# A change to a kernel

A Trainium2 kernel in raw Bass. Each change is traced through the code before it is run; then its result is given, and at the end why.

## The inputs

From the reference program:

~~~python
D_MODEL = 1024
BATCH = 1
SEQ = 512
DEPTH = 1
DEC_BATCH = 1
DEC_SEQ = 1024
PAST_LEN = 128
N_HEADS_ATTN = 8
QK_NOPE_DIM = 64
QK_ROPE_DIM = 32
V_HEAD_DIM = 64
Q_LORA_RANK = 256
KV_LORA_RANK = 128
ROPE_THETA = 10000.0
Q_BLOCK = 128
D_ATTN = N_HEADS_ATTN * V_HEAD_DIM
N_HEADS_SSD = 8
SSD_HEAD_DIM = 64
D_SSD = N_HEADS_SSD * SSD_HEAD_DIM
SSD_GROUPS = 2
D_STATE = 64
D_CONV = 5
CHUNK = 128
CONV_DIM = D_SSD + 2 * SSD_GROUPS * D_STATE
D_MIX = D_ATTN + D_SSD
D_IN_PROJ = Q_LORA_RANK + KV_LORA_RANK + QK_ROPE_DIM + D_SSD + CONV_DIM + 2 * N_HEADS_SSD
N_EXPERTS = 16
CAPACITY_FACTOR = 2
D_EXPERT = 2048
N_MOD = 6
EPS = 1e-6
kernel_name = 'hymba_mla_ssd_ec_moe_encoder'
_drawn_inputs = setup_inputs
def setup_inputs(seed: int = 0) -> dict:
    key = jax.random.key(seed)
    ks = jax.random.split(key, 32)
    f32 = jnp.float32
    nrm = lambda k, shape, sc: jax.random.normal(k, shape, f32) * sc
    gain = lambda k, shape: 1.0 + 0.05 * jax.random.normal(k, shape, f32)
    L = DEPTH
    dt0 = jnp.exp(jax.random.uniform(ks[14], (L, 2, N_HEADS_SSD), f32, math.log(1e-3), math.log(1e-1)))
    return {
        'x_prompt': nrm(ks[0], (BATCH, SEQ, D_MODEL), 1.0),
        'x_sample': nrm(ks[1], (DEC_BATCH, DEC_SEQ, D_MODEL), 1.0),
        'c_prompt': nrm(ks[2], (BATCH, D_MODEL), 1.0),
        'c_sample': nrm(ks[3], (DEC_BATCH, D_MODEL), 1.0),
        'w_ada': nrm(ks[4], (L, D_MODEL, N_MOD * D_MODEL), 0.5 * D_MODEL ** -0.5),
        'b_ada': nrm(ks[5], (L, N_MOD * D_MODEL), 0.01),
        'norm1_w': gain(ks[6], (L, D_MODEL)),
        'w_in': nrm(ks[7], (L, D_MODEL, D_IN_PROJ), D_MODEL ** -0.5),
        'q_norm_w': gain(ks[8], (L, Q_LORA_RANK)),
        'w_uq': nrm(ks[9], (L, Q_LORA_RANK, N_HEADS_ATTN * (QK_NOPE_DIM + QK_ROPE_DIM)), Q_LORA_RANK ** -0.5),
        'kv_norm_w': gain(ks[10], (L, KV_LORA_RANK)),
        'w_ukv': nrm(ks[11], (L, KV_LORA_RANK, N_HEADS_ATTN * (QK_NOPE_DIM + V_HEAD_DIM)), KV_LORA_RANK ** -0.5),
        'attn_norm_w': gain(ks[12], (L, D_ATTN)),
        'conv_w': nrm(ks[13], (L, D_CONV, CONV_DIM), D_CONV ** -0.5),
        'conv_b': nrm(ks[15], (L, CONV_DIM), 0.01),
        'a_log': jnp.log(jax.random.uniform(ks[16], (L, 2, N_HEADS_SSD), f32, 1.0, 16.0)),
        'dt_bias': dt0 + jnp.log(-jnp.expm1(-dt0)),
        'd_skip': gain(ks[17], (L, N_HEADS_SSD)),
        'ssd_norm_w': gain(ks[18], (L, D_SSD)),
        'w_out': nrm(ks[19], (L, D_MIX, D_MODEL), D_MIX ** -0.5),
        'norm2_w': gain(ks[20], (L, D_MODEL)),
        'w_router': nrm(ks[21], (L, D_MODEL, N_EXPERTS), D_MODEL ** -0.5),
        'w_gate': nrm(ks[22], (L, N_EXPERTS, D_MODEL, D_EXPERT), D_MODEL ** -0.5),
        'w_up': nrm(ks[23], (L, N_EXPERTS, D_MODEL, D_EXPERT), D_MODEL ** -0.5),
        'w_down': nrm(ks[24], (L, N_EXPERTS, D_EXPERT, D_MODEL), D_EXPERT ** -0.5),
        'final_norm_w': gain(ks[25], (D_MODEL,)),
    }
def setup_inputs(seed=0):
    import zlib
    import numpy as np
    out = dict(_drawn_inputs(seed))
    spreads = {}
    factors = {'b_ada': 3.719,
     'norm1_w': 3.203,
     'q_norm_w': 8.0,
     'kv_norm_w': 4.241,
     'attn_norm_w': 5.35,
     'conv_b': 8.0,
     'd_skip': 148.817,
     'ssd_norm_w': 4.385,
     'norm2_w': 5.853}
    for name, (base, spread) in spreads.items():
        noise = np.random.default_rng([zlib.crc32(name.encode()), seed]).standard_normal(out[name].shape)
        drawn = base * np.exp(spread * noise) if base else spread * noise
        out[name] = __import__('jax').numpy.asarray(drawn.astype(out[name].dtype))
    for name, factor in factors.items():
        out[name] = (out[name] * factor).astype(out[name].dtype)
    return out
~~~

## The kernel

This version passes the check below. Parts that the changes do not touch are left out, as marked.

~~~python
from contextlib import ExitStack
import concourse.bass as bass
from concourse import mybir
ALU = mybir.AluOpType
ACT = mybir.ActivationFunctionType
AX_X = mybir.AxisListType.X
F32 = mybir.dt.float32
U32 = mybir.dt.uint32
F32R = mybir.dt.float32r
P = 128
D = 1024
KD = D // P
T_OF = (512, 1024)
NT = sum(T_OF) // P
TILES = ((0, 4), (4, 12))
NH, DN, DR, DV = 8, 64, 32, 64
DQK = DN + DR
QL, KVL = 256, 128
NS, HP, DS = 8, 64, 64
# ... lines 20 to 27 left out
CAP = (64, 128)
# ... lines 29 to 50 left out
        for n, (ahead, step) in enumerate(phases):
# ... lines 52 to 55 left out
def request_pipeline(eng, phases):
# ... lines 57 to 59 left out
        for ahead, step in phases:
            if 0 <= t + ahead < n:
                step(first + t + ahead, t + ahead, (t + ahead) % 2)
    lo = (1 - least) // 2
# ... lines 64 to 76 left out
class Order:
    def __init__(self, eng, sem, base=0):
        self.eng, self.sem, self.base, self.n = eng, sem, base, 0
    def link(self, ins):
        self.n += 1
        ins.then_inc(self.sem, 1)
        self.eng.wait_ge(self.sem, self.base + self.n)
class Core:
    def __init__(self, nc, ctx, io):
        self.nc, self.ctx, self.io = nc, ctx, io
        self.banks = ctx.enter_context(nc.psum_tensor("banks", [P, 8 * 512], F32))
        self.ps = [self.banks[:, 512 * i:512 * i + 512] for i in range(8)]
        self.masks = self.sbuf("masks", [P, 6, P])
        self.cols = self.sbuf("cols", [P, NCOL])
# ... lines 91 to 104 left out
        self.sems, self.kept, self.spent = {}, {}, []
        self.ident = self.masks[:, M_ID, :]
    def sbuf(self, name, shape, dtype=F32):
        return self.ctx.enter_context(self.nc.sbuf_tensor(name, shape, dtype))
    def small(self, name, shape, dtype=F32):
        return self.stage.enter_context(self.nc.sbuf_tensor(name, shape, dtype))
    def once(self, name, shape, dtype=F32):
# ... lines 112 to 117 stand in the diff
        return self.sems[name]
    def release(self):
# ... lines 120 to 133 left out
        return self.nc.dram_tensor(name, shape, F32, kind="Internal").ap()
# ... lines 135 to 137 left out
    def at(self, start, *dims):
        n = 1
        for d in dims:
            n *= d
        for t, size in self.parts:
            if start < size:
                break
            start -= size
        assert start + n <= size, (start, n, size)
        v = t[:, start:start + n]
        names = ["a", "b", "c", "d"][:len(dims)]
        if len(dims) == 1:
            return v
        return v.rearrange(f"p ({' '.join(names)}) -> p {' '.join(names)}", **dict(zip(names, dims)))
ARENA = 44032
A_KT, A_WUQ, A_V = 0, 8192, 9728
A_KN, A_JUNKM, A_MIXT = 13824, 15360, 15872
A_QN, A_CN, A_CT2, A_ROT = 17920, 19456, 20224, 20992
A_REC, A_CBDT, A_QT = 21504, 25472, 27520
A_KROT, A_MODT, A_E = 29568, 29824, 29952
A_LATER = 31168
A_SLAB = A_NAT = A_LATER
A_P, A_PT, A_O, A_Y, A_OT = 35264, 37312, 39360, 41408, 43456
# ... lines 161 to 184 left out
L_DT, L_Z, L_X = NAT, NAT + 16, NAT + 16 + DSSD
# ... lines 186 to 189 left out
F_FULL = 12096
# ... lines 191 to 197 left out
def rope(eng, link, out1, out2, x1, x2, cos, sin, t):
    eng.tensor_tensor(t[0], x1, cos, ALU.mult)
    eng.tensor_tensor(t[1], x2, sin, ALU.mult)
    eng.tensor_tensor(t[2], x2, cos, ALU.mult)
# ... lines 202 to 207 stand in the diff
                 core.scanned[:, 0:hi - lo - 1, :]).then_inc(core.sem(f"ssd_sb_out{r}"), 16)
class EarlyKeys:
    def __init__(self, core, F):
        A, E, sem = core.lasting, core.early, core.sem
        self.core, self.nc, self.sem = core, core.nc, sem
        self.lat = E.at(E_NAT, TILES[0][1], NAT - QL)
        self.wukv, self.cq = E.at(E_WUKV, NH * (DN + DV)), E.at(E_CQ, QL)
        self.junk, self.cT = F.at(F_KJUNK, 768), F.at(F_KT4, 4, P)
        self.ss, self.ln, self.rstd = (F.at(F_KSS + 8 * n, 8) for n in range(3))
        self.kT, self.wuq, self.v = A.at(A_KT, NH, 1024), A.at(A_WUQ, 2, NH * DQK), A.at(A_V, 8, NH, DV)
        self.kn = [A.at(A_KN + 768 * j, NH, DQK) for j in range(2)]
        self.qn, self.cqT, self.qT = A.at(A_QN, NH, DQK), A.at(A_CT2, 3, P), A.at(A_QT, NH, P)
        self.krot = [[A.at(A_KROT + 64 * t + 16 * i, 16) for i in range(4)] for t in range(4)]
        self.qrot = [A.at(A_ROT + P * i, NH, 16) for i in range(4)]
        self.kv_order, self.kv_rstd, self.cn_done, self.turned, self.cT_done, self.kv_mm = (
            sem(n) for n in ("kv_act_order", "kv_rstd", "ckv_normed", "ckv_turned", "ckvT_done", "kv_mm"))
        self.rot_order, self.kn_done, self.v_done, self.k_turned, self.kT_done = (
            sem(n) for n in ("k_rot_order", "kn_done", "v_done", "k_turned", "kT_done"))
        self.q_order, self.q_rstd, self.cq_normed, self.cq_turned, self.cqT_done, self.q_mm, self.q_copied = (
            sem(n) for n in ("q_act_order", "q_rstd", "cq_normed", "cq_turned", "cqT_done", "q_mm", "q_copied"))
        self.rope_order, self.q_roped, self.q_turned, self.qT_done = (
            sem(n) for n in ("att_rope_order", "q_roped", "q_turned", "qT_done"))
# ... lines 230 to 233 left out
        self.kv = core.banks[:, 512:1536].rearrange("p (h e) -> p h e", h=NH)
        self.q_bank = core.ps[0]
    def load_latents(self, sp):
        core, sem, E = self.core, self.sem, self.core.early
        lo, hi = TILES[0]
# ... lines 239 to 245 left out
        core, sem = self.core, self.sem
# ... lines 247 to 252 left out
    def steps(self, dve):
        nc, kept = self.nc, self.core.kept
        high, low = kept["steps_high"], kept["steps_low"]
# ... lines 256 to 260 left out
    def terms(self, pool, turns, d):
        core, kept = self.core, self.core.kept
        if d == 0:
            wait_apart(pool, self.steps_done, 1, turns)
        for part, steps in enumerate((kept["steps_high"][:].bitcast(F32), kept["steps_low"][:])):
            ins = self.nc.gpsimd.tensor_tensor(
# ... lines 267 to 269 left out
    def spread_dt(self, pool, d):
        ins = self.nc.gpsimd.tensor_tensor(
# ... lines 272 to 297 left out
        nc.scalar.activation(self.cq, self.cq, ACT.Copy, scale=self.rstd[:, 4:5]).then_inc(self.cq_normed, 1)
    def turn_c(self, pe):
        core, nc = self.core, self.nc
# ... lines 301 to 310 left out
        core, nc = self.core, self.nc
# ... lines 312 to 321 left out
        core, nc = self.core, self.nc
# ... lines 323 to 329 left out
        for half in range(2):
# ... lines 331 to 341 left out
        core, eng = self.core, self.nc.gpsimd
        order, rot, kn = Order(pool, self.rot_order, t), self.krot[t], self.kn[t % 2]
# ... lines 344 to 346 left out
        spread = [r.unsqueeze(1).broadcast_to([P, NH, 16]) for r in rot]
# ... lines 348 to 354 left out
        core, nc = self.core, self.nc
# ... lines 356 to 369 left out
        h0, h1 = ((0, 5), (5, 8))[part]
# ... lines 371 to 381 left out
        h0, h1 = ((0, 5), (5, 8))[part]
# ... lines 383 to 387 left out
        order = Order(pool, self.rope_order)
        cos, sin = (self.core.rope[:, 0, s:s + 1, :].broadcast_to([P, NH, 16]) for s in range(2))
        x1, x2 = self.qn[:, :, DN:DN + 16], self.qn[:, :, DN + 16:]
        rope(self.nc.gpsimd, order.link, x1, x2, x1, x2, cos, sin, self.qrot).then_inc(self.q_roped, 1)
    def turn_q(self, pe, part):
        if part:
            pe.wait_ge(self.qT_done, 1)
        else:
            pe.wait_ge(self.q_roped, 1)
        for h in range(4):
            mm = self.nc.tensor.transpose(self.q_bank[0:DQK, h * P:(h + 1) * P], self.qn[:, 4 * part + h, :], self.core.ident)
        mm.then_inc(self.q_turned, 1)
# ... lines 400 to 404 left out
    nc, io, sem = core.nc, core.io, core.sem
# ... lines 406 to 408 left out
    full, junk = [A.at(F_FULL, KD, P), *(E.at(E_FULL, KD, P) for _ in range(NT - 1))], E.at(E_FULL, D)
# ... lines 410 to 436 left out
    heads = lambda t: t.rearrange("p (h e) -> p h e", h=NS)
# ... lines 438 to 445 left out
        sem(n) for n in ("xn_turned", "h_full_act", "h_full_dve", "h_high", "h_low"))
# ... lines 447 to 452 left out
        sem(n) for n in ("conv_silu", "b_groups", "x_turned", "cb_mm", "x_nat", "cb_out", "x_weighted", "state_mm", "state_scan"))
# ... lines 454 to 476 left out
    core.scanned = sb
# ... lines 478 to 1215 left out
            early.rope_k(pool, 3, turns)
# ... lines 1217 to 1225 stand in the diff
    rot = [A.at(A_KROT + 16 * i, 16) for i in range(4)]
    ss, ln, rstd = (core.small(f"kv_{n}", [P, 2]) for n in ("ss", "ln", "rstd"))
    junk = A.at(A_KROT + 64, P)
# ... lines 1229 to 1234 stand in the diff
        return nat[:, bass.ds(g, 1), lo:hi].rearrange("p o c -> p (o c)")
    first = TILES[1][0]
    def act_steps(act):
        def stats(g, i, j):
            nc.scalar.activation(junk, latent(g, 0, KVL), ACT.Square,
                                 accum_out=ss[:, j:j + 1]).then_inc(order_a, 1)
# ... lines 1241 to 1245 left out
        def turned_c(g, i, j):
            act.wait_ge(turned, g + 1)
            nc.scalar.activation(cT[j][:, 2, :], core.ps[0][:, 0:P], ACT.Copy,
                                 scale=core.col("kv_norm")).then_inc(cT_done, 1)
        return stats, turned_c
    def on_act(act):
        stats, turned_c = act_steps(act)
# ... lines 1253 to 1265 stand in the diff
            dve.wait_ge(rstd_done, g + 1)
# ... lines 1267 to 1269 left out
    def on_dve(dve):
        norm = dve_steps(dve)
        def take_kv(g, i, j):
            order = Order(dve, rot_order, g)
# ... lines 1274 to 1300 stand in the diff
        pe.wait_ge(sem("w_ukv_in"), 16)
        turn_c = pe_steps(pe)
        def expand(g, i, j):
            pe.wait_ge(cT_done, g + 1)
# ... lines 1305 to 1308 left out
        def turn_k(g, i, j):
            pe.wait_ge(kn_done, g + 1)
# ... lines 1311 to 1319 stand in the diff
            act.wait_ge(sem("kv_in1"), 16)
# ... lines 1321 to 1330 left out
Q_STATS, Q_TURN, Q_MM0, Q_MM1, Q_ROPE, Q_T0, Q_T1 = range(7)
def mixers(core, A, r, own_keys, ahead):
    nc, io, sem = core.nc, core.io, core.sem
    lo, hi = TILES[r]
# ... lines 1335 to 1337 left out
    half = nkt // 2
    kT = A.at(A_KT, NH, 1024)
    wuq = A.at(A_WUQ, 2, NH * DQK)
    v = A.at(A_V, 8, NH, DV)
    prob = [A.at(A_P + 1024 * b, 1024) for b in range(2)]
# ... lines 1343 to 1349 stand in the diff
    cT = [A.at(A_CT2 + 384 * j, 3, P) for j in range(2)]
    rot = [A.at(A_ROT + P * i, NH, 16) for i in range(4)]
    junk = A.at(A_JUNKM, 512)
# ... lines 1353 to 1364 left out
    q_ss, q_ln, q_rstd, o_ss, o_ln, o_rstd, top, bias, s_ss, s_ln, s_rstd = (
# ... lines 1366 to 1368 left out
    inv = core.once("att_inv", [P, 2, NH])
    heads = lambda t: t.rearrange("p (h e) -> p h e", h=NS)
    cq_in, tile_in, mix_out = ([sem(f"{n}{j}") for j in range(2)] for n in ("cq_in", "ssd_tile_in", "mix_stored"))
    q_rstd_done, cq_normed, cq_turned, cqT_done, q_mm, q_copied, q_roped, q_turned, qT_done = (
        sem(n) for n in ("q_rstd", "cq_normed", "cq_turned", "cqT_done", "q_mm", "q_copied", "q_roped", "q_turned", "qT_done"))
    scored, topped, biased, exped, p_turned, pT_act, pT_dve = (
        sem(n) for n in ("scored", "topped", "biased", "exped", "p_turned", "pT_act", "pT_dve"))
    valued, oT_copied, o_back, o_done, o_rstd_done, o_normed, o_turned, o_mixed = (
        sem(n) for n in ("valued", "oT_copied", "o_back", "o_done", "o_rstd", "o_normed", "o_turned", "o_mixed"))
    act_order, o_order, rope_order, inv_done = sem("q_act_order"), sem("att_o_order"), sem("att_rope_order"), sem("att_inv")
    terms_f, terms_b, seg_mm, e_done, m_done, dt_spread, cbdt_order, xd_done = (
        sem(n) for n in ("terms_f", "terms_b", "seg_mm", "seg_exp", "m_done", "dt_spread", "cb_dt_order", "xd_done"))
    off_mm, off_done, diag_mm, y_order, gated, y_sq, s_rstd_done, y_normed, y_turned, y_mixed = (
        sem(n) for n in ("off_mm", "off_done", "diag_mm", "y_order", "y_gated", "y_sumsq", "y_rstd", "y_normed", "y_turned", "y_mixed"))
    steps_high, steps_done = sem("triangles_and_steps_high"), sem("steps_split")
    pool_turns, dve_turns = sem("mix_pool_turns"), sem("mix_dve_turns")
    b_pT, b_oT, b_x, b_y = core.ps[4:8]
# ... lines 1386 to 1389 left out
        sem(n) for n in ("late_slab_in", "late_rows_mm", "late_rows_out", "late_turned", "late_cols"))
# ... lines 1391 to 1404 left out
    def after(i, more):
        return more or r == 0, i + 1 if more else 0
    def early(g):
# ... lines 1408 to 1413 stand in the diff
            if not (isinstance(g, int) and g < 2):
                sp.wait_ge(cq_normed, g - 1)
            sp.dma_start(cq[j], core.nat[bass.ds(g, 1), :, 0:QL].rearrange("o p c -> p (o c)")).then_inc(cq_in[j], 16)
        def load_tile(g, j):
            if not (isinstance(g, int) and g < 2):
                sp.wait_ge(gated, g - 1)
            sp.dma_start(tile[j], core.ssd_in[bass.ds(g, 1)].rearrange("o p c -> p (o c)")).then_inc(tile_in[j], 16)
# ... lines 1421 to 1459 left out
    def on_act(act):
        def front(step, g, i, j):
            if step == Q_STATS:
                act.wait_ge(cq_in[j], turn_of(g, j) + 16)
                nc.scalar.activation(junk[:, 0:QL], cq[j], ACT.Square,
                                     accum_out=q_ss[:, j:j + 1]).then_inc(act_order, 1)
# ... lines 1466 to 1470 left out
            elif step == Q_TURN:
                act.wait_ge(cq_turned, g + 1)
                for k in range(2):
                    ins = nc.scalar.activation(cT[j][:, k, :], b_x[:, k * P:(k + 1) * P], ACT.Copy,
# ... lines 1475 to 1484 stand in the diff
                                 ACT.Exp, bias=bias[:, h % 2:h % 2 + 1], scale=SCALE,
                                 accum_out=total[:, j, h:h + 1]).then_inc(exped, 1)
        def copy_oT(g):
            act.wait_ge(valued, g + 1)
# ... lines 1489 to 1495 stand in the diff
            act.wait_ge(o_order, g * 2 + 2)
            nc.scalar.activation(o_rstd[:, j:j + 1], o_ln[:, j:j + 1], ACT.Exp, scale=-0.5).then_inc(o_rstd_done, 1)
        def mix_o(g, j):
            act.wait_ge(o_turned, g + 1)
            nc.scalar.activation(mix[j][:, 0:4, :].rearrange("p c t -> p (c t)"), b_x, ACT.Copy).then_inc(o_mixed, 1)
# ... lines 1501 to 1506 left out
        def y_stats(g):
            act.wait_ge(gated, g + 1)
            for grp in range(2):
                nc.scalar.activation(junk[:, 256 * grp:256 * grp + 256], y[:, 3, 256 * grp:256 * grp + 256],
                                     ACT.Square, accum_out=s_ss[:, grp:grp + 1]).then_inc(y_sq, 1)
# ... lines 1512 to 1515 left out
        def mix_y(g, j):
# ... lines 1517 to 1519 left out
            nc.scalar.activation(mix[j][:, 4:8, :].rearrange("p c t -> p (c t)"), b_y, ACT.Copy).then_inc(y_mixed, 1)
# ... lines 1521 to 1526 stand in the diff
        def body(g, i, j, before, more, further):
            follows, place = after(i, more)
            for h in range(NH):
# ... lines 1530 to 1532 left out
                nc.scalar.activation(probT[h % 2][:, 0:half, :],
                                     b_pT[:, 0:half * P].rearrange("p (k q) -> p k q", k=half),
                                     ACT.Copy).then_inc(pT_act, 1)
                if h < 2:
                    seg_exp(g, h)
                if h + 1 < NH:
# ... lines 1539 to 1546 stand in the diff
                    for n in range(2):
                        stats_ahead(act, n)
# ... lines 1549 to 1564 left out
    def on_dve(dve):
        def front(step, g, i, j):
# ... lines 1567 to 1569 left out
            elif step == Q_ROPE:
                order = Order(dve, rope_order, g)
# ... lines 1572 to 1577 stand in the diff
                part = step - Q_T0
# ... lines 1579 to 1584 stand in the diff
                                    AX_X, ALU.max).then_inc(topped, 1)
            dve.wait_ge(topped, g * NH + (h + 1))
            nc.vector.tensor_scalar(bias[:, h % 2:h % 2 + 1], top[:, h % 2:h % 2 + 1], -SCALE, None,
                                    ALU.mult).then_inc(biased, 1)
        def steps(g, j):
# ... lines 1590 to 1594 left out
            nc.vector.tensor_tensor(step_lo[:, j], dta[j], step_hi[:, j].bitcast(F32), ALU.subtract).then_inc(steps_done, 1)
        def terms(g, j, part):
            dve.wait_ge(steps_done, g + 1)
            dve.wait_ge(seg_mm, g * 2)
            nc.vector.tensor_tensor(r_sum[:, part, 0], core.masks[:, M_LE, :].unsqueeze(1).broadcast_to([P, NS, P]),
                                    (step_hi[:].bitcast(F32), step_lo[:])[part][:, j, 0:8].unsqueeze(2)
                                    .broadcast_to([P, NS, P]), ALU.mult).then_inc(terms_f, 1)
# ... lines 1602 to 1628 left out
        def add_skip(g):
            dve.wait_ge(y_order, g * 3 + 1)
            dve.wait_ge(xd_done, g + 1)
            nc.vector.tensor_tensor(y[:, 0], y[:, 0], y[:, 2], ALU.add).then_inc(y_order, 1)
        def gate(g, j):
            dve.wait_ge(diag_mm, g + 1)
            dve.wait_ge(y_order, g * 3 + 2)
            nc.vector.tensor_tensor(y[:, 0], y[:, 0], b_y, ALU.add).then_inc(y_order, 1)
            dve.wait_ge(y_order, g * 3 + 3)
            nc.vector.tensor_tensor(y[:, 3], y[:, 0], z[j], ALU.mult).then_inc(gated, 1)
# ... lines 1639 to 1643 left out
            ins.then_inc(y_normed, 1)
        def divide(g, j):
# ... lines 1646 to 1656 stand in the diff
        def late_columns(n):
            dve.wait_ge(late_turned, n + 1)
            return mod_columns(nc, core, b_x[:, 2 * P:3 * P], n + 4).then_inc(late_done, 1)
# ... lines 1660 to 1665 stand in the diff
            tops(lo, 0)
            if not r:
                front(Q_STATS, lo + 1, 1, 1)
                join_dt(lo)
        def body(g, i, j, before, more, further):
            follows, place = after(i, more)
            for h in range(NH):
# ... lines 1673 to 1692 left out
                                      ).then_inc(pT_dve, 1)
# ... lines 1694 to 1701 stand in the diff
                    terms(g + 1, 1 - j, 0)
                if follows and h == 7:
# ... lines 1704 to 1725 left out
    def on_pe(pe):
        def front(step, g, i, j):
            if step == Q_TURN:
# ... lines 1729 to 1731 left out
                if r and not (isinstance(i, int) and i < 2):
                    pe.wait_ge(late_out, i - 1)
                if r and not (isinstance(i, int) and i < 3):
                    pe.wait_ge(late_done, i - 2)
                for k in range(2):
# ... lines 1737 to 1743 stand in the diff
                    pe.wait_ge(cqT_done, g + 1)
                for k in range(2):
                    mm = nc.tensor.matmul(b_x[:, 0:(h1 - h0) * DQK], cT[j][:, k, :],
                                          wuq[:, k, h0 * DQK:h1 * DQK], start=(k == 0), stop=(k == 1))
                mm.then_inc(q_mm, 1)
            elif step in (Q_T0, Q_T1):
                part = step - Q_T0
                if part:
                    pe.wait_ge(qT_done, g * 2 + 1)
                else:
                    pe.wait_ge(q_roped, g + 1)
# ... lines 1755 to 1768 stand in the diff
                pe.wait_ge(exped, g * NH + (h + 1))
                if not (isinstance(g, int) and g == 0 and h == 0):
                    pe.wait_ge(pT_act, g * NH + h)
            elif keys_n == 512 and not (isinstance(g, int) and g == 0 and h < 2):
# ... lines 1773 to 1785 left out
        def back_o(g):
            pe.wait_ge(oT_copied, g + 1)
            for m in range(4):
                mm = nc.tensor.transpose(b_oT[:, m * P:(m + 1) * P], oT[:, m * P:(m + 1) * P], core.ident)
# ... lines 1790 to 1799 stand in the diff
            pe.wait_ge(terms_b, g + 1)
            if grp:
                pe.wait_ge(e_done, g * 2 + 1)
            elif behind is not None:
# ... lines 1804 to 1810 left out
        def off(g, j, more):
            pe.wait_ge(e_done, g * 2 + 2)
            pe.wait_ge(cbdt_order, g * 2 + 2)
            if more:
                pe.wait_ge(q_copied, g * 2 + 4)
# ... lines 1816 to 1830 left out
        def late_turn(n):
            pe.wait_ge(late_out, n + 1)
            nc.tensor.transpose(b_x[:, 2 * P:3 * P], slab_rows, core.ident).then_inc(late_turned, 1)
        def diag(g, j):
            pe.wait_ge(m_done, g * 2 + 2)
            pe.wait_ge(off_done, g * 2 + 2)
            for h in range(NS):
# ... lines 1838 to 1845 stand in the diff
        def first():
            if r:
# ... lines 1848 to 1854 stand in the diff
        def body(g, i, j, before, more, further):
            follows, place = after(i, more)
            for h in range(NH):
                if h + 1 < NH:
                    scores(g, h + 1, j)
                elif more:
# ... lines 1861 to 1871 left out
                if h == 3:
# ... lines 1873 to 1885 stand in the diff
                        if not (isinstance(i, int) and i == 0):
                            late_turn(i - 1)
# ... lines 1888 to 1894 stand in the diff
                back_o(g)
# ... lines 1896 to 1903 left out
    def on_pool(pool):
        def terms(g, j):
            wait_apart(pool, steps_done, g + 1, pool_turns)
            wait_apart(pool, seg_mm, g * 2, pool_turns)
            for part, steps in enumerate((step_hi[:].bitcast(F32), step_lo[:])):
                ins = nc.gpsimd.tensor_tensor(r_sum[:, part, 1], core.masks[:, M_GE, :].unsqueeze(1).broadcast_to([P, NS, P]),
# ... lines 1910 to 1932 left out
def attend(core, A):
    nc = core.nc
    core.sem("kv_in1")
    later, ahead = keys(core, A)
# ... lines 1937 to 1961 left out
A_OX = 11776
A_GROW = A_OX + 9216
A_AFF = A_GROW + 2048
A_RANK = A_AFF + 1024
# ... lines 1966 to 1972 left out
    nc, io, sem = core.nc, core.io, core.sem
# ... lines 1974 to 1976 left out
    best, place, mirror, mirror_place, first, gap = (A.at(A_RANK + CAP[1] * n, CAP[1])[0:80, :] for n in range(6))
# ... lines 1978 to 1982 left out
    x, x2, xn = ([A.at(A_OX + D * (2 * b + j), D) for j in range(2)] for b in range(3))
    hT = [A.at(A_OX + D * (6 + j), KD, P) for j in range(2)]
    junk = A.at(A_OX + 8 * D, D)
    gate_row = A.at(A_GROW, 2, D)
    aff = aff_rows(A, 0)
    ss, ln, rstd, top, total, inv = (core.small(f"out_{n}", [P, 2]) for n in ("ss", "ln", "rstd", "top", "total", "inv"))
# ... lines 1989 to 1991 left out
    rows_mm, rows_done, proj_mm, gated, x2_done = (
        sem(n) for n in ("gate_rows_mm", "gate_rows", "out_mm", "out_gated", "x2_done"))
    act_order, rstd_done, xn_done, turned, hT_act, hT_dve = (
        sem(n) for n in ("out_act_order", "out_rstd", "out_xn", "out_turned", "h2T_act", "h2T_dve"))
    logit_parts, parts_done, picked, wr_clear, logits, topped, exped, inv_done, soft_done, aff_turned, aff_done = (
        sem(n) for n in ("logit_parts", "logit_parts_out", "logit_pick", "router_clear", "logits", "logit_top", "logit_exp", "logit_inv", "soft_done", "aff_turned", "aff_done"))
# ... lines 1998 to 2310 left out
    nc, io, sem = core.nc, core.io, core.sem
# ... lines 2312 to 2339 left out
    weight, junk = core.early.at(E_WEIGHT, D), core.early.at(E_JUNK, 512)
# ... lines 2341 to 2353 left out
        sem(n) for n in ("last_prompt_mm", "last_sample_mm", "last_low_taken", "last_order", "last_prompt_added",
                         "last_sample_added", "last_sumsq", "last_sample_rstd"))
# ... lines 2356 to 2895 left out
SHARED = 8192
# ... lines 2897 to 2901 left out
def encoder_layer(nc, io):
    with ExitStack() as ctx:
        core = Core(nc, ctx, io)
        def run(stages, *sizes):
            with ExitStack() as memory:
                parts = [(memory.enter_context(nc.sbuf_tensor(f"arena_{stages[0].__name__}", [P, size], F32)), size)
                         if isinstance(size, int) else size for size in sizes]
# ... lines 2909 to 2911 left out
        with ExitStack() as both:
            core.early = Arena((both.enter_context(nc.sbuf_tensor("h_or_keys_or_sums", [P, EARLY], F32)), EARLY))
# ... lines 2914 to 2921 stand in the diff
                    ("steps_high", [P, 2, 16], F32R), ("steps_low", [P, 2, 16], F32))}
                core.lasting = Arena(*lasting)
                run([inputs], FRONT)
                core.retire(AFTER_INPUTS)
                run([attend], *lasting, ARENA - A_LATER)
                core.retire(AFTER_ATTEND)
            run([output], shared, OUT - SHARED)
            run([experts], shared)
# ... lines 2930 to 2932 left out
def packed(inputs):
# ... lines 2934 to 2940 left out
    inv = (1.0 / (10000.0 ** (np.arange(0, DR, 2, dtype=np.float32) / DR))).astype(np.float32)
# ... lines 2942 to 2957 left out
    for name, shape in _OUTS:
# ... lines 2959 to 2962 left out
~~~

## The check

Each version is built for the chip and then run in the instruction-level simulator with its race detector on. The run must end, and the outputs must be finite and agree with the reference within bounds. A version can fail by a data race, a semaphore race, a deadlock, NaN or inf, wrong values, a read of memory that it has not written, or a refusal by the build. The simulator fills memory that was never written with NaN and refuses most reads of bytes that still belong to an earlier tile. The race detector takes semaphore waits and drains, with what follows from them, as order. Queue order serves between TensorE's matmuls and transposes, except in the row-tile case below; on another engine it does not order a compute instruction's write after an earlier compute instruction's read, whatever the distance. It also counts as data races, when nothing orders them, two engines on one PSUM bank and 32-partition quadrant, reads included; two matmuls from different row tiles of one tiling mode into one bank and quadrant; and two Pool instructions in which different Q7 cores both read or both write the same 16 partitions, the cores being counted from each operand's start partition. A wait on an engine's compute instruction covers its earlier compute instructions. Most reads of SBUF or PSUM bytes last written under another tensor's name are refused, padding included.

## Change 1, to the kernel above

~~~diff
--- before.py
+++ after.py
@@ -112,6 +112,11 @@
         if name not in self.kept:
             self.kept[name] = self.small(name, shape, dtype)
         return self.kept[name]
+    def rounded(self, name, start, *shape):
+        if name not in self.kept:
+            part = SHARED if start >= SHARED else 0
+            self.kept[name] = self.nc.alloc_sbuf_tensor_at(name, [P, *shape], F32R, offset=self.place[part] + 4 * (start - part))
+        return self.kept[name]
     def sem(self, name):
         if name not in self.sems:
             self.sems[name] = self.nc.alloc_semaphore(name)
@@ -202,6 +207,14 @@
     link(eng.tensor_tensor(t[3], x1, sin, ALU.mult))
     eng.tensor_tensor(out1, t[0], t[1], ALU.subtract)
     return eng.tensor_tensor(out2, t[2], t[3], ALU.add)
+def rope_thrice(eng, link, out1, out2, x1, x2, cos, sin, t):
+    eng.tensor_tensor(t[0], x1, cos, ALU.mult)
+    eng.tensor_tensor(t[1], x2, sin, ALU.mult)
+    eng.tensor_tensor(t[2], x2, cos, ALU.mult)
+    link(eng.tensor_tensor(t[3], x1, sin, ALU.mult))
+    a, b, c, d = (part.unsqueeze(2).broadcast_to([P, NH, 3, 16]) for part in t)
+    eng.tensor_tensor(out1, a, b, ALU.subtract)
+    return eng.tensor_tensor(out2, c, d, ALU.add)
 def store_scanned(core, sp, r):
     lo, hi = TILES[r]
     sp.dma_start(core.ssd_in.rearrange("t p c -> p t c")[:, lo:hi - 1, R_SB:R_DT],
@@ -1217,9 +1230,10 @@
 def keys(core, A):
     nc, io, sem = core.nc, core.io, core.sem
     nat = A.at(A_NAT, NT, NAT - QL)
-    kT = A.at(A_KT, NH, 1024)
+    k_parts, k_rope = core.rounded("k_parts", A_KT, NH, 1024), core.rounded("k_rope", A_KN, 1024)
     wuq, wukv = A.at(A_WUQ, 2, NH * DQK), core.early.at(E_WUKV, NH * (DN + DV))
-    kn = [A.at(A_KN + 768 * j, NH, DQK) for j in range(2)]
+    kn = [A.at(A_P + 1024 * j, NH, 2, DN) for j in range(2)]
+    kn_rope = [A.at(A_E + 1024 + 3 * DR * j, 3, DR) for j in range(2)]
     v = A.at(A_V, 4096)
     cn = [A.at(A_CN + 384 * j, 384) for j in range(2)]
     cT = [A.at(A_CT2 + 384 * j, 3, P) for j in range(2)]
@@ -1229,6 +1243,10 @@
     order_a, rstd_done, cn_done = sem("kv_act_order"), sem("kv_rstd"), sem("ckv_normed")
     turned, cT_done, kv_mm, rot_order = sem("ckv_turned"), sem("ckvT_done"), sem("kv_mm"), sem("k_rot_order")
     kn_done, v_done, k_turned, kT_done = (sem(n) for n in ("kn_done", "v_done", "k_turned", "kT_done"))
+    kT_high = sem("kT_high")
+    rope_bank = core.ps[0][0:3 * DR, 0:P]
+    def turned_nope(half):
+        return core.ps[3 + half].rearrange("p (h t) -> p h t", h=4)
     def kv_banks(j):
         return core.ps[6:8] if j else core.ps[1:3]
     def latent(g, lo, hi):
@@ -1253,13 +1271,15 @@
         def take_kv(g, i, j):
             act.wait_ge(kv_mm, g + 1)
             kv = kv_banks(j)[0].rearrange("p (h e) -> p h e", h=4)
-            nc.scalar.activation(kn[j][:, 0:4, 0:DN], kv[:, :, 0:DN], ACT.Copy)
+            nc.scalar.activation(kn[j][:, 0:4], kv[:, :, 0:DN].unsqueeze(2).broadcast_to([P, 4, 2, DN]), ACT.Copy)
             nc.scalar.activation(v[:, bass.ds(i * 512, 256)].rearrange("p (h e) -> p h e", h=4), kv[:, :, DN:],
                                  ACT.Copy).then_inc(v_done, 1)
         def take_kT(g, i, j):
             act.wait_ge(k_turned, g + 1)
-            nc.scalar.activation(kT[0:DQK, 0:4, bass.ds(i * P, P)],
-                                 core.ps[3][0:DQK, :].rearrange("p (h t) -> p h t", h=4), ACT.Copy).then_inc(kT_done, 1)
+            for half in range(2):
+                nc.scalar.activation(k_parts[:, 4 * half:4 * half + 4, bass.ds(i * P, P)], turned_nope(half), ACT.Copy
+                                     ).then_inc(kT_high, 1)
+            nc.scalar.activation(k_rope[0:3 * DR, bass.ds(i * P, P)], rope_bank, ACT.Copy).then_inc(kT_high, 1)
         request_pipeline(act, [(3, stats), (2, turned_c), (1, take_kv), (0, take_kT)])
     def dve_steps(dve):
         def norm(g, i, j):
@@ -1274,27 +1294,34 @@
             dve.wait_ge(kn_done, g)
             kr = latent(g, KVL, KVL + DR)
             ropes = core.rope[:, bass.ds(i, 1)].rearrange("p o s f -> p (o s f)")
-            spread = [t.unsqueeze(1).broadcast_to([P, NH, 16]) for t in rot]
             nc.vector.tensor_tensor(rot[0], kr[:, 0:16], ropes[:, 0:16], ALU.mult)
             nc.vector.tensor_tensor(rot[1], kr[:, 16:32], ropes[:, 16:32], ALU.mult)
             nc.vector.tensor_tensor(rot[2], kr[:, 16:32], ropes[:, 0:16], ALU.mult)
             order.link(nc.vector.tensor_tensor(rot[3], kr[:, 0:16], ropes[:, 16:32], ALU.mult))
-            nc.vector.tensor_tensor(kn[j][:, :, DN:DN + 16], spread[0], spread[1], ALU.subtract)
-            nc.vector.tensor_tensor(kn[j][:, :, DN + 16:], spread[2], spread[3], ALU.add)
+            thrice = [t.unsqueeze(1).broadcast_to([P, 3, 16]) for t in rot]
+            nc.vector.tensor_tensor(kn_rope[j][:, :, 0:16], thrice[0], thrice[1], ALU.subtract)
+            nc.vector.tensor_tensor(kn_rope[j][:, :, 16:], thrice[2], thrice[3], ALU.add)
             dve.wait_ge(kv_mm, g + 1)
             kv = kv_banks(j)[1].rearrange("p (h e) -> p h e", h=4)
-            nc.vector.tensor_copy(kn[j][:, 4:8, 0:DN], kv[:, :, 0:DN])
+            nc.vector.tensor_copy(kn[j][:, 4:8], kv[:, :, 0:DN].unsqueeze(2).broadcast_to([P, 4, 2, DN]))
             nc.vector.tensor_copy(v[:, bass.ds(i * 512 + 256, 256)].rearrange("p (h e) -> p h e", h=4),
                                   kv[:, :, DN:]).then_inc(kn_done, 1)
         def take_kT(g, i, j):
-            dve.wait_ge(k_turned, g + 1)
-            nc.vector.tensor_copy(kT[0:DQK, 4:8, bass.ds(i * P, P)],
-                                  core.ps[4][0:DQK, :].rearrange("p (h t) -> p h t", h=4)).then_inc(kT_done, 1)
+            for half in range(2):
+                dve.wait_ge(kT_high, i * 3 + (half + 1))
+                low = k_parts[64:128, 4 * half:4 * half + 4, bass.ds(i * P, P)]
+                ins = nc.vector.tensor_tensor(low, turned_nope(half)[64:128], low.bitcast(F32), ALU.subtract)
+            ins.then_inc(kT_done, 1)
+            dve.wait_ge(kT_high, i * 3 + 3)
+            low = k_rope[0:DR, bass.ds(i * P, P)]
+            nc.vector.tensor_tensor(low, rope_bank[0:DR], low.bitcast(F32), ALU.subtract).then_inc(kT_done, 1)
         request_pipeline(dve, [(3, norm), (1, take_kv), (0, take_kT)])
     def pe_steps(pe):
         def turn_c(g, i, j):
             pe.wait_ge(cn_done, g + 1)
             pe.wait_ge(cT_done, g)
+            if not isinstance(i, int) or i >= 3:
+                pe.wait_ge(kT_done, g * 2 - 4)
             nc.tensor.transpose(core.ps[0][:, 0:P], cn[j][:, QL:], core.ident).then_inc(turned, 1)
         return turn_c
     def on_pe(pe):
@@ -1311,9 +1338,9 @@
             pe.wait_ge(v_done, g + 1)
             pe.wait_ge(kT_done, g * 2)
             for h in range(NH):
-                mm = nc.tensor.transpose(core.ps[3 + h // 4][0:DQK, h % 4 * P:(h % 4 + 1) * P], kn[j][:, h, :],
-                                         core.ident)
-            mm.then_inc(k_turned, 1)
+                nc.tensor.transpose(core.ps[3 + h // 4][:, h % 4 * P:(h % 4 + 1) * P], kn[j][:, h].rearrange("p a e -> p (a e)"), core.ident)
+            pe.wait_ge(cT_done, min(g + 3, NT) if isinstance(g, int) else g + 3)
+            nc.tensor.transpose(rope_bank, kn_rope[j].rearrange("p a e -> p (a e)"), core.ident).then_inc(k_turned, 1)
         request_pipeline(pe, [(2, turn_c), (1, expand), (0, turn_k)])
     def stats_ahead(act, j):
         if j == 0:
@@ -1343,7 +1370,13 @@
     probT = [A.at(A_PT + 1024 * b, 8, P) for b in range(2)]
     qn = [A.at(A_QN + 768 * j, NH, DQK) for j in range(2)]
     qT = [A.at(A_QT + 1024 * j, NH, P) for j in range(2)]
-    o = [A.at(A_O + 1024 * j, 2, NH * DV) for j in range(2)]
+    o = [A.at(A_O + 1024 * j, NH * DV) for j in range(2)]
+    k_parts, k_rope = core.rounded("k_parts", A_KT, NH, 1024), core.rounded("k_rope", A_KN, 1024)
+    q_high, q_low = (core.rounded(f"q_{name}", A_QT + 1024 * n, NH, P) for n, name in enumerate(("high", "low")))
+    q_rope = [core.rounded(f"q_rope{half}", A_O + 1024 * half + 512, 4, P) for half in range(2)]
+    qT_high = sem("qT_high")
+    q_twice = [A.at(at, 4, 2, DN) for at in (A_KN + 1024, A_QN)]
+    q_thrice, q_raw = A.at(A_QN + 512, NH, 3, DR), A.at(A_QN + 1280, NH, DR)
     oT = A.at(A_OT, NH * DV)
     cq = [core.early.at(E_CQ + QL * j, QL) for j in range(2)]
     cn = [A.at(A_CN + 384 * j, 384) for j in range(2)]
@@ -1408,6 +1441,16 @@
         return isinstance(g, int) and g < 2
     def turn_of(g, j):
         return (g - j) * 8
+    def of_long(g):
+        return r == 1 or g >= TILES[1][0]
+    def query_heads(part, g):
+        return ((0, 4), (4, 8))[part] if of_long(g) else ((0, 5), (5, 8))[part]
+    def q_bank(part, ahead):
+        if ahead:
+            return (b_x, b_y, core.ps[2], core.ps[3])[part]
+        return (b_x, b_x, b_y, b_y)[part]
+    def by_head(bank):
+        return bank.rearrange("p (h t) -> p h t", h=4)
     def on_sp(sp):
         sp.wait_ge(sem(f"ssd_sb_out{r}"), 16)
         def load_cq(g, j):
@@ -1475,10 +1518,23 @@
                                                scale=core.col("q_norm", k))
                 ins.then_inc(cqT_done, 1)
             elif step in (Q_MM0, Q_MM1):
-                part, h0, h1 = (0, 0, 5) if step == Q_MM0 else (1, 5, 8)
+                part = step - Q_MM0
+                h0, h1 = query_heads(part, g)
                 act.wait_ge(q_mm, g * 2 + (part + 1))
+                if of_long(g):
+                    made = b_x[:, 0:4 * DQK].rearrange("p (h e) -> p h e", h=4)
+                    nc.scalar.activation(q_twice[part], made[:, :, 0:DN].unsqueeze(2).broadcast_to([P, 4, 2, DN]), ACT.Copy)
+                    nc.scalar.activation(q_raw[:, h0:h1, :], made[:, :, DN:], ACT.Copy).then_inc(q_copied, 1)
+                    return
                 nc.scalar.activation(qn[j][:, h0:h1, :].rearrange("p h e -> p (h e)"),
                                      b_x[:, 0:(h1 - h0) * DQK], ACT.Copy).then_inc(q_copied, 1)
+        def take_high(part, g, ahead=False):
+            act.wait_ge(q_turned, g * 4 + (part - 7))
+            bank, half = by_head(q_bank(part, ahead)), part // 2
+            if part % 2 == 0:
+                nc.scalar.activation(q_high[:, 4 * half:4 * half + 4, :], bank, ACT.Copy).then_inc(qT_high, 1)
+            else:
+                nc.scalar.activation(q_rope[half][0:3 * DR], bank[0:3 * DR], ACT.Copy).then_inc(qT_high, 1)
         def exps(g, h, j):
             act.wait_ge(biased, g * NH + (h + 1))
             nc.scalar.activation(prob[h % 2][:, 0:keys_n], core.banks[:, h % 2 * 1024:h % 2 * 1024 + keys_n],
@@ -1489,7 +1545,7 @@
             nc.scalar.activation(oT, b_oT, ACT.Copy).then_inc(oT_copied, 1)
         def o_stats(g, j):
             act.wait_ge(o_done, g + 1)
-            nc.scalar.activation(junk, o[j][:, 0, :], ACT.Square, accum_out=o_ss[:, j:j + 1]).then_inc(o_order, 1)
+            nc.scalar.activation(junk, o[j], ACT.Square, accum_out=o_ss[:, j:j + 1]).then_inc(o_order, 1)
             act.wait_ge(o_order, g * 2 + 1)
             nc.scalar.activation(o_ln[:, j:j + 1], o_ss[:, j:j + 1], ACT.Ln, bias=core.eps[:, 0:1],
                                  scale=1.0 / (NH * DV)).then_inc(o_order, 1)
@@ -1521,6 +1577,8 @@
         def first():
             if r:
                 keys_act(act)
+                for part in range(4):
+                    take_high(part, lo, True)
             else:
                 front(Q_STATS, lo + 1, 1, 1)
             exps(lo, 0, 0)
@@ -1539,8 +1597,10 @@
                     exps(g, h + 1, j)
                 elif more:
                     exps(g + 1, 0, 1 - j)
-                if follows and h < 6:
+                if follows and (h < 4 or h < 6 and not r and more):
                     front(h + 1, g + 1, place, 1 - j)
+                if r and follows and h >= 4:
+                    take_high(h - 4, g + 1)
                 if before and h == 2:
                     o_stats(g - 1, 1 - j)
                 if not r and not more and h == 3:
@@ -1572,6 +1632,11 @@
                 dve.wait_ge(q_copied, g * 2 + 2)
                 ropes = core.rope[:, bass.ds(i, 1)].rearrange("p o s f -> p (o s) f")
                 cos, sin = (ropes[:, s:s + 1, :].broadcast_to([P, NH, 16]) for s in range(2))
+                if of_long(g):
+                    x1, x2 = q_raw[:, :, 0:16], q_raw[:, :, 16:]
+                    rope_thrice(nc.vector, order.link, q_thrice[:, :, :, 0:16], q_thrice[:, :, :, 16:], x1, x2, cos, sin, rot
+                                ).then_inc(q_roped, 1)
+                    return
                 x1, x2 = qn[j][:, :, DN:DN + 16], qn[j][:, :, DN + 16:]
                 rope(nc.vector, order.link, x1, x2, x1, x2, cos, sin, rot).then_inc(q_roped, 1)
             elif step in (Q_T0, Q_T1):
@@ -1579,6 +1644,15 @@
                 dve.wait_ge(q_turned, g * 2 + (part + 1))
                 nc.vector.tensor_copy(qT[j][0:DQK, 4 * part:4 * part + 4, :],
                                       b_x[0:DQK, :].rearrange("p (h t) -> p h t", h=4)).then_inc(qT_done, 1)
+        def take_low(part, g, ahead=False):
+            dve.wait_ge(qT_high, g * 4 + (part - 15))
+            bank, half = by_head(q_bank(part, ahead)), part // 2
+            if part % 2 == 0:
+                hs = slice(4 * half, 4 * half + 4)
+                nc.vector.tensor_tensor(q_low[:, hs, :], bank, q_high[:, hs, :].bitcast(F32), ALU.subtract).then_inc(qT_done, 1)
+            else:
+                low = q_rope[half][DR:2 * DR]
+                nc.vector.tensor_tensor(low, bank[DR:2 * DR], low.bitcast(F32), ALU.subtract).then_inc(qT_done, 1)
         def tops(g, h):
             dve.wait_ge(scored, g * NH + (h + 1))
             nc.vector.tensor_reduce(top[:, h % 2:h % 2 + 1], core.banks[:, h % 2 * 1024:h % 2 * 1024 + keys_n],
@@ -1646,11 +1720,11 @@
             nc.vector.reciprocal(inv[:, j], total[:, j]).then_inc(inv_done, 1)
             dve.wait_ge(o_back, g + 1)
             dve.wait_ge(inv_done, g + 1)
-            nc.vector.tensor_tensor(heads(o[j][:, 0]), heads(b_oT), inv[:, j].unsqueeze(2).broadcast_to([P, NH, DV]),
+            nc.vector.tensor_tensor(heads(o[j]), heads(b_oT), inv[:, j].unsqueeze(2).broadcast_to([P, NH, DV]),
                                     ALU.mult).then_inc(o_done, 1)
         def norm_o(g, j):
             dve.wait_ge(o_rstd_done, g + 1)
-            nc.vector.tensor_scalar(o[j][:, 1], o[j][:, 0], o_rstd[:, j:j + 1], None, ALU.mult).then_inc(o_normed, 1)
+            nc.vector.tensor_scalar(o[j], o[j], o_rstd[:, j:j + 1], None, ALU.mult).then_inc(o_normed, 1)
         def late_rows(n):
             dve.wait_ge(late_mm, n + 1)
             nc.vector.tensor_copy(slab_rows, b_x[:, 3 * P:4 * P]).then_inc(late_out, 1)
@@ -1660,6 +1734,8 @@
         def first():
             if r:
                 keys_dve(dve)
+                for part in range(4):
+                    take_low(part, lo, True)
             else:
                 for d in range(2):
                     nc.vector.tensor_copy(turns_r[:, d], core.masks[:, (M_GT, M_LT)[d], :]).then_inc(steps_high, 1)
@@ -1694,8 +1770,10 @@
                 if h == 3:
                     take_off(g, j, 0)
                     take_off(g, j, 1)
-                if follows and h < 6:
+                if follows and (h < 4 or h < 6 and not r and more):
                     front(h + 1, g + 1, place, 1 - j)
+                if r and follows and h >= 4:
+                    take_low(h - 4, g + 1)
                 if follows and h == 2:
                     steps(g + 1, 1 - j)
                 if follows and h == 3:
@@ -1737,7 +1815,8 @@
                     mm = nc.tensor.transpose(b_x[:, k * P:(k + 1) * P], cn[j][:, k * P:(k + 1) * P], core.ident)
                 mm.then_inc(cq_turned, 1)
             elif step in (Q_MM0, Q_MM1):
-                part, h0, h1 = (0, 0, 5) if step == Q_MM0 else (1, 5, 8)
+                part = step - Q_MM0
+                h0, h1 = query_heads(part, g)
                 if part:
                     pe.wait_ge(q_copied, g * 2 + 1)
                 else:
@@ -1755,14 +1834,39 @@
                 for h in range(4):
                     mm = nc.tensor.transpose(b_x[0:DQK, h * P:(h + 1) * P], qn[j][:, 4 * part + h, :], core.ident)
                 mm.then_inc(q_turned, 1)
+        def turn_q(part, g, ahead=False):
+            if part == 0:
+                pe.wait_ge(q_roped, g + 1)
+            elif part == 2 and not ahead:
+                pe.wait_ge(gated, g)
+            elif not ahead:
+                pe.wait_ge(qT_done, g * 4 + (part - 8))
+            bank = q_bank(part, ahead)
+            for n in range(4):
+                cols = slice(n * P, n * P + P)
+                if part % 2 == 0:
+                    mm = nc.tensor.transpose(bank[:, cols], q_twice[part // 2][:, n].rearrange("p a e -> p (a e)"), core.ident)
+                else:
+                    mm = nc.tensor.transpose(bank[0:3 * DR, cols], q_thrice[:, part // 2 * 4 + n].rearrange("p a e -> p (a e)"),
+                                             core.ident)
+            mm.then_inc(q_turned, 1)
         def scores(g, h, j):
-            if h == 0:
+            if not r and h == 0:
                 pe.wait_ge(qT_done, g * 2 + 2)
+            if r and h == 0:
+                pe.wait_ge(qT_done, g * 4 - 6)
+            if r and (h == 4 or h == 1 and isinstance(g, int) and g == lo):
+                pe.wait_ge(qT_done, g * 4 - 4)
             for k0 in range(0, keys_n, 512):
                 if k0 and not (isinstance(g, int) and g == lo and h < 2):
                     pe.wait_ge(pT_dve, g * NH + (h - 1))
-                mm = nc.tensor.matmul(core.banks[:, h % 2 * 1024 + k0:h % 2 * 1024 + k0 + 512],
-                                      qT[j][0:DQK, h, :], kT[0:DQK, h, k0:k0 + 512], start=True, stop=True)
+                out, cols = core.banks[:, h % 2 * 1024 + k0:h % 2 * 1024 + k0 + 512], slice(k0, k0 + 512)
+                if not r:
+                    mm = nc.tensor.matmul(out, qT[j][0:DQK, h, :], kT[0:DQK, h, cols], start=True, stop=True)
+                else:
+                    nc.tensor.matmul(out, q_high[:, h, :], k_parts[:, h, cols], start=True, stop=False)
+                    nc.tensor.matmul(out, q_low[:, h, :], k_parts[:, h, cols], start=False, stop=False)
+                    mm = nc.tensor.matmul(out, q_rope[h // 4][0:3 * DR, h % 4, :], k_rope[0:3 * DR, cols], start=False, stop=True)
             mm.then_inc(scored, 1)
         def turn_p(g, h, part):
             if not part:
@@ -1790,10 +1894,14 @@
             mm.then_inc(o_back, 1)
         def turn_o(g, j, more):
             pe.wait_ge(o_normed, g + 1)
-            if more:
+            if more and r:
+                pe.wait_ge(qT_done, g * 4 + 2)
+            elif more:
                 pe.wait_ge(qT_done, g * 2 + 6)
+            elif not r:
+                pe.wait_ge(q_copied, g * 2 + 6)
             for c in range(4):
-                mm = nc.tensor.transpose(b_x[:, c * P:(c + 1) * P], o[j][:, 1, c * P:(c + 1) * P], core.ident)
+                mm = nc.tensor.transpose(b_x[:, c * P:(c + 1) * P], o[j][:, c * P:(c + 1) * P], core.ident)
             mm.then_inc(o_turned, 1)
         def seg(g, grp, behind):
             pe.wait_ge(terms_f, g * 2 + 2)
@@ -1838,8 +1946,10 @@
                 mm = nc.tensor.matmul(b_y[:, h * HP:(h + 1) * HP], e[:, h, :], xnat[j][:, h * HP:(h + 1) * HP],
                                       start=True, stop=True)
             mm.then_inc(diag_mm, 1)
-        def turn_y(g):
+        def turn_y(g, more):
             pe.wait_ge(y_normed, g + 1)
+            if r and more:
+                pe.wait_ge(qT_done, g * 4)
             for c in range(4):
                 mm = nc.tensor.transpose(b_y[:, c * P:(c + 1) * P], y[:, 0, c * P:(c + 1) * P], core.ident)
             mm.then_inc(y_turned, 1)
@@ -1848,7 +1958,10 @@
                 keys_pe(pe)
                 for name in ("v_done", "kn_done"):
                     pe.wait_ge(sem(name), NT)
+                for part in range(3):
+                    turn_q(part, lo, True)
                 pe.wait_ge(sem("kT_done"), 2 * NT)
+                turn_q(3, lo, True)
             if not r:
                 pe.wait_ge(steps_high, 3)
             scores(lo, 0, 0)
@@ -1873,13 +1986,15 @@
                     off(g, j, follows)
                 if h == 4:
                     diag(g, j)
-                if follows and h < 6:
+                if follows and (h < 4 or h < 6 and not r and more):
                     front(h + 1, g + 1, place, 1 - j)
+                if r and more and h >= 4:
+                    turn_q(h - 4, g + 1)
                 turn_p(g, h, 1)
                 if before and h == 0:
                     back_o(g - 1)
                 if before and h == 6:
-                    turn_o(g - 1, 1 - j, follows)
+                    turn_o(g - 1, 1 - j, more)
                 if h == 7:
                     if r:
                         pe.wait_ge(o_mixed, g)
@@ -1888,7 +2003,7 @@
                         late_products(i)
                     if not r and not more:
                         turn_ahead(pe)
-                    turn_y(g)
+                    turn_y(g, more)
         def last(g, j):
             values(g, 3).then_inc(valued, 1)
             if r:
@@ -2914,8 +3029,10 @@
             with ExitStack() as first:
                 core.h_parts = [first.enter_context(nc.sbuf_tensor(f"h_parts{b}", [P, KD, 2, 256], F32R)) for b in range(2)]
                 core.w_in = [first.enter_context(nc.sbuf_tensor(f"w_in_{n}", [P, KD, DIN], F32R)) for n in ("high", "low")]
+            core.place = {0: nc.sbuf_base}
             shared = (both.enter_context(nc.sbuf_tensor("keys_or_w_out", [P, SHARED], F32)), SHARED)
             with ExitStack() as weights:
+                core.place[SHARED] = nc.sbuf_base
                 lasting = [shared, (weights.enter_context(nc.sbuf_tensor("attention", [P, A_LATER - SHARED], F32)), A_LATER - SHARED)]
                 core.kept = {name: weights.enter_context(nc.sbuf_tensor(name, shape, dtype)) for name, shape, dtype in (
                     ("decay_steps", [P, 2, 2, NS, P], F32R), ("triangles", [P, 2, P], F32R),
~~~

### Trace

1. The diff, hunk by hunk.
 - `rounded` places an F32R tensor at `self.place[part] + 4 * (start - part)`.
 - `rope_thrice` writes three copies of the rotated keys or queries.
 - `keys`: `k_parts` (A_KT, 8192 words), `k_rope` (A_KN, 1024), `kn` moved to A_P, `kn_rope` at A_E + 1024, semaphore `kT_high`, `rope_bank` in ps[0].
 - Key `take_kv` and `take_kT` on ACT and DVE: duplicated nope part, then high and low parts. PE: `turn_c` gains a `kT_done` wait and `turn_k` gains a `cT_done` wait.
 - `mixers`: `o` becomes one 512-word buffer per slot. `q_high` and `q_low` sit at A_QT, `q_rope` at A_O + 1024*half + 512; `q_twice`, `q_thrice`, `q_raw` and `qT_high` are new.
 - Helpers `of_long`, `query_heads`, `q_bank`; ACT `take_high`; DVE `take_low`; PE `turn_q`.
 - `scores`: three matmuls per 512 keys for r = 1. `norm_o` works in place. `turn_o` and `turn_y` get new waits.
 - `encoder_layer`: `place` is recorded before "keys_or_w_out" and before "attention".

2. Key values. `kn[j]` holds [k, k] per head, so a transpose gives k on rows 0..63 and again on 64..127. ACT writes the rounded copy to all 128 rows of `k_parts`, and DVE replaces rows 64..127 by the bank minus that copy. Rows are then [high; low], and q_high plus q_low against them give all four products. For rope, `k_rope` is [low, high, high] and `q_rope` is [high, low, high], which gives three products. The arithmetic is sound.

3. Is ps[0] shared safely between `turn_c` and `rope_bank`? With i = 3, g = 7, `turn_c` waits `kT_done >= 10`. The four early tiles give 8 and tile 4 gives 2, so tile 4's rope reads are over. `turn_k` at g = 4 waits `cT_done >= 7`, so ACT's reads of turned tiles 4 to 6 are over before the rope transpose writes. The last trip, g = 11, takes min(14, 12) = 12. Both directions are closed.

4. Do ACT and DVE meet in one bank in `take_kT`? DVE's read of ps[3] waits `kT_high >= i*3 + 1`, ACT's copy of that same bank. The ps[4] read waits for +2, the rope read for +3. No bank is shared at one time.

5. The ahead queries. `turn_q` parts 0 to 2 use ps[6], ps[7], ps[2] after `v_done` and `kn_done` reach NT, which ends the reads of `kv_banks`. Part 3 uses ps[3] after `kT_done >= 24`. `scores(lo, 0)` writes ps[0] and ps[1]. `scores(lo, 1)` writes ps[2] and ps[3] only after `qT_done >= 4*4 - 4 = 12`: 8 from the prompt tiles plus four `take_low`. The count agrees.

6. Query staging. `q_twice` lies at 14848..15360 and 17920..18432, `q_thrice` at 18432..19200, `q_raw` at 19200..19456 = A_CN. All are inside "attention", and the last of the old `qn` readers are PE transposes earlier than the `q_mm` that ACT waits on. `kn_rope` ends at 29952 + 1024 + 192 = 31168 = A_LATER exactly. These fit.

7. Does `rounded` name the bytes it intends? `place[0]` is the base of "keys_or_w_out", so `k_parts` covers words 0..8192 of it. `place[SHARED]` is the base of "attention", which holds 31168 - 8192 = 22976 words. `k_rope` (13824..14848), `q_high` (27520..28544) and `q_low` (28544..29568) fall inside it.

8. `q_rope` starts at 39360 + 512 = 39872 and 40896, both above A_LATER = 31168. Those logical words belong to the third part, `run([attend], *lasting, ARENA - A_LATER)`, a tensor entered later. Is it adjacent to "attention"? No: `core.kept` is entered in between, through the same `weights` stack: "decay_steps" 2*2*8*128 = 4096 words, "triangles" 256, "steps_high" 32, "steps_low" 32, together 4416. `place` has no entry for the third part, and `rounded` picks only 0 or SHARED.

9. So, with allocation growing upward as `nc.sbuf_base` is used here, `q_rope[0]` lands on logical words 39872 - 4416 = 35456..35968, and `q_rope[1]` on 36480..36992. `prob[0]` is A_P = 35264..36288 and `prob[1]` is 36288..37312. Each `q_rope` half lies wholly inside one `prob` buffer. Small alignment padding would shift this by tens of words and not remove the overlap.

10. Follow the first long tile, g = lo = 4. ACT's `take_high` writes `q_rope` after the last key transpose, so the overlap with `kn` at A_P does no harm. DVE makes the low rows. PE runs `scores(4, 0)`, then in `body` at h = 0 `scores(4, 1)`, whose third matmul reads `q_rope[0][0:96, 1, :]`, logical 35584..35712.

11. ACT's `first` ends with `exps(lo, 0, 0)`, which writes `prob[0][:, 0:1024]` on all 128 partitions. Its only wait is `biased >= 33`. That comes from `tops(4, 0)`, which waits `scored >= 33`, the end of head 0's scores. Is head 1's read ordered with this write? `scores(4, 1)` waits `qT_done >= 12`, and its `pT_dve` wait is skipped for g == lo and h < 2. Nothing in it waits on `exped`, and `exps` does not wait on `scored >= 34`. PE's read and ACT's write of the same bytes are unordered: a data race.

12. What follows? `turn_p(4, 0)` waits `exped`, so by `scores(4, 2)` the words of `q_rope[0]` were last written under the arena's name. That read would be refused, and the values would be probabilities rather than queries. This is certain too, but it comes after the race.

13. Remaining places. `norm_o` in place reads `o` after `o_rstd_done`, which is after ACT's Square, so it is ordered. In r = 1 `turn_o` waits `qT_done >= g*4 + 2`; at g = 5, the body that holds `turn_o(4)` has take_low parts 0 and 1 for g + 1 = 6 to finish, bringing 8 + 4 + 4 + 2 = 18 + ... For the argument 4 the wait is 18: tiles 4 and 5 give 16, and parts 0 and 1 of tile 6 give 18. `turn_y(5)` waits 20, all four parts. No cycle appears here.

14. Forecast: the first fault met is the unordered pair `exps(4, 0)` against `scores(4, 1)` on the misplaced `q_rope[0]`, present on every schedule. PE issues `scores(4, 1)` before the reduction and exponential of head 0.

Verdict before the run: it fails with a data race (chance of passing: 4 in 100).

### Result

The version failed with a data race.

~~~text
RaceCondition: Single-core race (core 0)
WRITE(arena_attend) without proper synchronization with prior op READ(q_rope0_4221) which is PE instruction #2493, but this WRITE is only synchronized with PE instructions through #2487.
Prior Instruction I-8029 :  PE Matmult out=[dt.float32@banks_set+1536:[[4096, 128], [1, 512]]] in=[dt.float32r@k_rope_4218_set+512:[[1024, 96], [1, 512]], dt.float32r@q_rope0_4221_set+128:[[512, 96], [1, 128]]] start_tensor_calc=False stop_tensor_calc=True tile_size=(128, 128) tile_position=(0, 0)  update:S[scored]++1
Current Instruction I-5029 : ACT Activation wait:S[biased]>=33 out=[dt.float32@arena_attend_set+4096:[[12864, 128], [1, 1024]], dt.float32@att_total_set:[[16, 128], [1, 1]]] in=[dt.float32@banks_set:[[4096, 128], [1, 1024]], dt.float32@mix_bias_set:[[2, 128], [1, 1]], 0.10206207261596575, 0] func=ActivationFunctionType.Exp  update:S[exped]++1
~~~

## Trying a fix

Steps 8 to 11 found it. WRITE(arena_attend) at +4096 is `prob[0]` in `exps(4, 0)`, waiting only for `biased` 33; READ(q_rope0_4221) at +128 is head 1's third matmul, PE #2493. `rounded` needs the third part's own base, recorded where `arena_attend` is entered.

~~~diff
--- before.py
+++ after.py
@@ -115,5 +115,5 @@
     def rounded(self, name, start, *shape):
         if name not in self.kept:
-            part = SHARED if start >= SHARED else 0
+            part = A_LATER if start >= A_LATER else SHARED if start >= SHARED else 0
             self.kept[name] = self.nc.alloc_sbuf_tensor_at(name, [P, *shape], F32R, offset=self.place[part] + 4 * (start - part))
         return self.kept[name]
@@ -3041,4 +3041,5 @@
                 run([inputs], FRONT)
                 core.retire(AFTER_INPUTS)
+                core.place[A_LATER] = nc.sbuf_base
                 run([attend], *lasting, ARENA - A_LATER)
                 core.retire(AFTER_ATTEND)
~~~

`q_rope` now takes words 39872 to 40384 and 40896 to 41408, the halves that the shorter `o` buffers leave free, clear of `prob` and of `A_Y`. The base is read right before `run` enters `arena_attend`. The main risk is a fault hidden until now in the later long tiles: `turn_q` part 2 waits for `gated`, and the place of `gate` in the body is left out. The printed counts agree, so a pass is likelier. Chance of passing: 77 in 100.

The patched version passed the check.

The run confirms the patch: the version ends with outputs within bounds and no race. It was not run on a chip. The patch cures the fault by giving `q_rope` its own words; it adds no wait and gives up nothing of the change. `q_rope` is the only printed `rounded` tensor that starts above A_LATER. The try's worry about `gate` rested on left-out lines, and no deadlock appeared. One detail of the try is wrong: PE #2493, whose output starts at +1536, is the third matmul of head 1's second 512 keys, and so the head's sixth.

## Why change 1 failed

The rule is that a tensor placed by address needs the base of the allocation that holds its words. It comes from the code's layout: the arena is logical, and its parts need not be neighbours. Before the change, the queries went through `A.at`, which finds the part itself.

The result on a chip would be wrong too (not run): the bytes are physically shared, and the Trainium skill's architecture overview calls unsynchronized access to the same memory a real hazard.

The trace in hindsight. The trace's forecast was right. Steps 8 to 11 decided it, and they hold. One detail is false, and nothing rests on it: step 1 has `rope_thrice` write keys or queries, but only `mixers` calls it, for the queries, and `keys` makes its three copies inline. The 18 and 20 of step 13 hold, though its sum trails off.

Step 9 assumed that allocation grows upward; the overlap that the message reports bears this out. Step 6's claim about the old `qn` readers rests partly on left-out lines. Step 12's second fault, `scores(4, 2)` reading words last written as probabilities, was not run. It has the same cause, and the patched version does not have it.

To carry over. When a change places a tensor by address inside a logical arena built from several allocations, compute its physical offset from the base of the part that holds it. Where another base is used, add up every allocation entered between the parts and still held to see where the tensor lands. If it lands on another buffer, check the waits between the two users, and whether either still needs its contents after the other writes.
